# Final RMS-norm scaling shared between the Scalar and Vector engines, and the index-key projection on the Tensor engine split into two token halves

A Trainium2 kernel in raw Bass, reviewed for correctness before it was run.

## The reference

~~~python
import math
import jax, jax.numpy as jnp
from jax import lax
import numpy as np
D_MODEL = 2048
BATCH = 1
SEQ = 512
DEPTH = 1
RNN_WIDTH = D_MODEL // 2
RNN_BLOCKS = 16
RNN_BLOCK_DIM = RNN_WIDTH // RNN_BLOCKS
CONV_WIDTH = 4
LRU_C = 8.0
N_HEADS = 8
HEAD_DIM = 128
ATTN_WIDTH = N_HEADS * HEAD_DIM
IDX_HEADS = 16
IDX_DIM = 64
INDEX_TOPK_MAX = 256
Q_BLOCK = 64
D_FF = 4 * D_MODEL
NORM_EPS = 1e-6
SPLITS = (RNN_WIDTH, RNN_WIDTH, ATTN_WIDTH, ATTN_WIDTH, ATTN_WIDTH,
          IDX_HEADS * IDX_DIM, IDX_DIM, IDX_HEADS, D_MODEL, D_MODEL)
D_IN = sum(SPLITS)
SPLIT_OFFSETS = tuple(int(o) for o in np.cumsum(SPLITS)[:-1])
kernel_name = 'hybrid_rglru_dsa_gated_block'
def rms_norm(x, g):
    xf = x.astype(jnp.float32)
    y = xf * lax.rsqrt(jnp.mean(xf * xf, axis=-1, keepdims=True) + NORM_EPS)
    return (y * g.astype(jnp.float32)).astype(x.dtype)
def causal_depthwise_conv(x, w, b):
    S = x.shape[1]
    xp = jnp.pad(x, ((0, 0), (CONV_WIDTH - 1, 0), (0, 0)))
    y = b
    for j in range(CONV_WIDTH):
        y = y + w[j] * xp[:, j:j + S]
    return y
def block_diag_linear(x, w, b):
    B, S, C = x.shape
    xb = x.reshape(B, S, RNN_BLOCKS, RNN_BLOCK_DIM)
    y = jnp.einsum('bsnd,nde->bsne', xb, w).reshape(B, S, C)
    return y + b
def rg_lru(x, w_r, b_r, w_i, b_i, lam):
    xf = x.astype(jnp.float32)
    r = jax.nn.sigmoid(block_diag_linear(xf, w_r.astype(jnp.float32), b_r.astype(jnp.float32)))
    i = jax.nn.sigmoid(block_diag_linear(xf, w_i.astype(jnp.float32), b_i.astype(jnp.float32)))
    log_a = -LRU_C * r * jax.nn.softplus(-lam.astype(jnp.float32))
    a = jnp.exp(log_a)
    mult = jnp.sqrt(-jnp.expm1(2.0 * log_a))
    u = mult * i * xf
    def combine(left, right):
        a1, b1 = left
        a2, b2 = right
        return a1 * a2, a2 * b1 + b2
    _, h = lax.associative_scan(combine, (a, u), axis=1)
    return h.astype(x.dtype)
def dsa_sparse_attention(q, k, v, iq, ik, iw, slopes):
    B, S = q.shape[0], q.shape[1]
    n_keys = S
    topk = min(INDEX_TOPK_MAX, n_keys // 4)
    n_blocks = S // Q_BLOCK
    key_pos = jnp.arange(S, dtype=jnp.int32)
    idx_scale = IDX_DIM ** -0.5
    w_scale = IDX_HEADS ** -0.5
    attn_scale = HEAD_DIM ** -0.5
    def one_block(blk):
        start = blk * Q_BLOCK
        qb = lax.dynamic_slice_in_dim(q, start, Q_BLOCK, axis=1)
        iqb = lax.dynamic_slice_in_dim(iq, start, Q_BLOCK, axis=1)
        iwb = lax.dynamic_slice_in_dim(iw, start, Q_BLOCK, axis=1)
        q_pos = start + jnp.arange(Q_BLOCK, dtype=jnp.int32)
        logits = jnp.einsum('bqhd,bsd->bqhs', iqb, ik).astype(jnp.float32) * idx_scale
        index_score = jnp.einsum('bqhs,bqh->bqs', jax.nn.relu(logits),
                                 iwb.astype(jnp.float32) * w_scale)
        causal = key_pos[None, :] <= q_pos[:, None]
        index_score = jnp.where(causal[None], index_score, -jnp.inf)
        _, sel = lax.top_k(index_score, topk)
        k_sel = jax.vmap(lambda kk, ii: kk[ii])(k, sel)
        v_sel = jax.vmap(lambda vv, ii: vv[ii])(v, sel)
        s = jnp.einsum('bqhd,bqkhd->bhqk', qb, k_sel).astype(jnp.float32) * attn_scale
        dist = (q_pos[None, :, None] - sel).astype(jnp.float32)
        s = s - slopes[None, :, None, None] * dist[:, None]
        valid = sel <= q_pos[None, :, None]
        s = jnp.where(valid[:, None], s, -jnp.inf)
        p = jax.nn.softmax(s, axis=-1).astype(v.dtype)
        o = jnp.einsum('bhqk,bqkhd->bqhd', p, v_sel)
        return o.reshape(B, Q_BLOCK, N_HEADS * HEAD_DIM)
    out = lax.map(one_block, jnp.arange(n_blocks, dtype=jnp.int32))
    return out.transpose(1, 0, 2, 3).reshape(B, S, N_HEADS * HEAD_DIM)
def setup_inputs(seed: int = 0) -> dict:
    key = jax.random.key(seed)
    ks = jax.random.split(key, 20)
    f32 = jnp.float32
    def nrm(k, shape, fan_in):
        return jax.random.normal(k, shape, f32) * (fan_in ** -0.5)
    x = jax.random.normal(ks[0], (BATCH, SEQ, D_MODEL), f32)
    norm_mix_g = 1.0 + 0.02 * jax.random.normal(ks[1], (DEPTH, D_MODEL), f32)
    w_in = nrm(ks[2], (DEPTH, D_MODEL, D_IN), D_MODEL)
    conv_w = nrm(ks[3], (DEPTH, CONV_WIDTH, RNN_WIDTH), CONV_WIDTH)
    conv_b = 0.02 * jax.random.normal(ks[4], (DEPTH, RNN_WIDTH), f32)
    w_rg_r = nrm(ks[5], (DEPTH, RNN_BLOCKS, RNN_BLOCK_DIM, RNN_BLOCK_DIM), RNN_BLOCK_DIM)
    b_rg_r = 0.02 * jax.random.normal(ks[6], (DEPTH, RNN_WIDTH), f32)
    w_rg_i = nrm(ks[7], (DEPTH, RNN_BLOCKS, RNN_BLOCK_DIM, RNN_BLOCK_DIM), RNN_BLOCK_DIM)
    b_rg_i = 0.02 * jax.random.normal(ks[8], (DEPTH, RNN_WIDTH), f32)
    u = jax.random.uniform(ks[9], (DEPTH, RNN_WIDTH), f32, 0.9, 0.999)
    a0 = u ** (1.0 / LRU_C)
    lru_lambda = jnp.log(a0) - jnp.log1p(-a0)
    w_branch_rnn = nrm(ks[10], (DEPTH, RNN_WIDTH, D_MODEL), RNN_WIDTH)
    w_branch_attn = nrm(ks[11], (DEPTH, ATTN_WIDTH, D_MODEL), ATTN_WIDTH)
    w_out = nrm(ks[12], (DEPTH, D_MODEL, D_MODEL), D_MODEL)
    norm_mlp_g = 1.0 + 0.02 * jax.random.normal(ks[13], (DEPTH, D_MODEL), f32)
    w_mlp_up = nrm(ks[14], (DEPTH, D_MODEL, D_FF), D_MODEL)
    w_mlp_down = nrm(ks[15], (DEPTH, D_FF, D_MODEL), D_FF)
    norm_final_g = 1.0 + 0.02 * jax.random.normal(ks[16], (D_MODEL,), f32)
    return {'x': x, 'norm_mix_g': norm_mix_g, 'w_in': w_in, 'conv_w': conv_w,
            'conv_b': conv_b, 'w_rg_r': w_rg_r, 'b_rg_r': b_rg_r, 'w_rg_i': w_rg_i,
            'b_rg_i': b_rg_i, 'lru_lambda': lru_lambda, 'w_branch_rnn': w_branch_rnn,
            'w_branch_attn': w_branch_attn, 'w_out': w_out, 'norm_mlp_g': norm_mlp_g,
            'w_mlp_up': w_mlp_up, 'w_mlp_down': w_mlp_down, 'norm_final_g': norm_final_g}
def reference(x, norm_mix_g, w_in, conv_w, conv_b, w_rg_r, b_rg_r, w_rg_i, b_rg_i,
              lru_lambda, w_branch_rnn, w_branch_attn, w_out, norm_mlp_g,
              w_mlp_up, w_mlp_down, norm_final_g):
    B, S, _ = x.shape
    slopes = 2.0 ** (-8.0 * jnp.arange(1, N_HEADS + 1, dtype=jnp.float32) / N_HEADS)
    h = x
    for l in range(DEPTH):
        u = rms_norm(h, norm_mix_g[l])
        proj = u @ w_in[l]
        (rx, rgate, q, k, v, iq, ik, iw, gate_a, gate_b) = jnp.split(proj, SPLIT_OFFSETS, axis=-1)
        xc = causal_depthwise_conv(rx, conv_w[l], conv_b[l])
        ya = rg_lru(xc, w_rg_r[l], b_rg_r[l], w_rg_i[l], b_rg_i[l], lru_lambda[l]) * jax.nn.gelu(rgate)
        yb = dsa_sparse_attention(q.reshape(B, S, N_HEADS, HEAD_DIM),
                                  k.reshape(B, S, N_HEADS, HEAD_DIM),
                                  v.reshape(B, S, N_HEADS, HEAD_DIM),
                                  iq.reshape(B, S, IDX_HEADS, IDX_DIM), ik, iw, slopes)
        mixed = (jax.nn.sigmoid(gate_a) * (ya @ w_branch_rnn[l])
                 + jax.nn.sigmoid(gate_b) * (yb @ w_branch_attn[l]))
        h = h + mixed @ w_out[l]
        u = rms_norm(h, norm_mlp_g[l])
        h = h + jnp.square(jax.nn.relu(u @ w_mlp_up[l])) @ w_mlp_down[l]
    return rms_norm(h, norm_final_g)
_drawn_inputs = setup_inputs
def setup_inputs(seed=0):
    import zlib
    import numpy as np
    out = dict(_drawn_inputs(seed))
    spreads = {}
    factors = {'b_rg_r': 48.384, 'b_rg_i': 36.994, 'norm_mlp_g': 3.154, 'norm_final_g': 8.465}
    for name, (base, spread) in spreads.items():
        noise = np.random.default_rng([zlib.crc32(name.encode()), seed]).standard_normal(out[name].shape)
        drawn = base * np.exp(spread * noise) if base else spread * noise
        out[name] = __import__('jax').numpy.asarray(drawn.astype(out[name].dtype))
    for name, factor in factors.items():
        out[name] = (out[name] * factor).astype(out[name].dtype)
    return out
~~~

## The kernel before

This version passed the check below.

Parts that the change does not touch are left out, as marked.

~~~python
import numpy as np
import concourse.bass as bass
from concourse import mybir
F32 = mybir.dt.float32
F32R = mybir.dt.float32r
ACT = mybir.ActivationFunctionType
ALU = mybir.AluOpType
AX = mybir.AxisListType
P = 128
S = 512
D = 2048
RNN = D // 2
HEADS = 8
HD = 128
IDX_HEADS = 16
IDX_DIM = 64
D_FF = 4 * D
TOPK = min(256, S // 4)
LRU_C = 8.0
EPS = 1e-6
TT = S // P
KD = D // P
KR = RNN // P
PAD = 4
RXW = S + PAD
C_RX, C_RG, C_Q, C_K, C_V = 0, RNN, 2 * RNN, 3 * RNN, 4 * RNN
C_IQ = 5 * RNN
C_IK = C_IQ + IDX_HEADS * IDX_DIM
C_GA = C_IK + IDX_DIM + IDX_HEADS
C_GB = C_GA + D
IKW = IDX_DIM + IDX_HEADS
U_IQRX = 1
U_RG = U_IQRX + 16
U_GA = U_RG + 8
U_WR = U_GA + 16
U_HD = U_WR + 8
U_GB = U_HD + 24
U_WO = U_GB + 24
U_ML = U_WO + 16
MLP_GROUPS = 8
UNITS = U_ML + MLP_GROUPS * 16
B_IQRX = 1
B_RG = B_IQRX + 16
B_GA = B_RG + 8
B_WR = B_GA + 16
B_HD = B_WR + 16
B_GB = B_HD + 24
B_WO = B_GB + 32
B_ML = B_WO + 16
NEG = -3.0e38
CHUNK_W = [P * (t + 1) for t in range(TT)]
CHUNK_O = [sum(CHUNK_W[:t]) for t in range(TT)]
PACKED = sum(CHUNK_W)
PR_GMLP, PR_CW, PR_CB, PR_BR, PR_BI, PR_LAM = 0, 16, 48, 56, 64, 72
PR_ROWS = 80
LRU_DVE = ["conv0", "conv1", "conv2", "conv3", "asq", "var", "gated", "u", "scan", "y", "lo"]
LRU_ACT = ["r", "i", "a", "th", "mult", "hi"]
# ... lines 58 to 61 left out
class Semaphores:
    def __init__(self, nc):
        self.x_in = [nc.alloc_semaphore(f"x_in{t}") for t in range(TT)]
        self.gmix_in = nc.alloc_semaphore("gmix_in")
        self.ik_hi = nc.alloc_semaphore("ik_hi")
        self.ik_lo = nc.alloc_semaphore("ik_lo")
        self.iq_hi = nc.alloc_semaphore("iq_hi")
        self.kq_hi = nc.alloc_semaphore("kq_hi")
        self.fin_g = nc.alloc_semaphore("fin_g")
        self.fin_sum = nc.alloc_semaphore("fin_sum")
        self.par_in = nc.alloc_semaphore("par_in")
        self.g_in = nc.alloc_semaphore("g_in")
        self.ikd_in = nc.alloc_semaphore("ikd_in")
        self.bd_in = nc.alloc_semaphore("bd_in")
        self.h_in = nc.alloc_semaphore("h_in")
        self.out_st = nc.alloc_semaphore("out_st")
        self.ident_ok = nc.alloc_semaphore("ident_ok")
        self.zeros_ok = nc.alloc_semaphore("zeros_ok")
        self.mask_ok = nc.alloc_semaphore("mask_ok")
        self.par_t = nc.alloc_semaphore("par_t")
        self.par_ok = nc.alloc_semaphore("par_ok")
        self.lam_step = nc.alloc_semaphore("lam_step")
        self.x_ready = nc.alloc_semaphore("x_ready")
        self.xs_ready = nc.alloc_semaphore("xs_ready")
        self.ss_ready = nc.alloc_semaphore("ss_ready")
        self.root_table = nc.alloc_semaphore("root_table")
        self.rs_ready = nc.alloc_semaphore("rs_ready")
        self.feat_t = nc.alloc_semaphore("feat_t")
        self.feat_hi = nc.alloc_semaphore("feat_hi")
        self.feat_lo = nc.alloc_semaphore("feat_lo")
        self.hi_ready = nc.alloc_semaphore("hi_ready")
        self.lo_ready = nc.alloc_semaphore("lo_ready")
        self.quarter = nc.alloc_semaphore("quarter")
        self.drained = nc.alloc_semaphore("drained")
        self.iwt = nc.alloc_semaphore("iwt")
        self.iw_ok = nc.alloc_semaphore("iw_ok")
        self.idx_mm = nc.alloc_semaphore("idx_mm")
        self.relu_done = nc.alloc_semaphore("relu_done")
        self.acc_done = nc.alloc_semaphore("acc_done")
        self.topk_step = nc.alloc_semaphore("topk_step")
        self.sel_ok = nc.alloc_semaphore("sel_ok")
        self.lru_mm = nc.alloc_semaphore("lru_mm")
        self.lru_v = nc.alloc_semaphore("lru_v")
        self.lru_a = nc.alloc_semaphore("lru_a")
        self.scores_ready = nc.alloc_semaphore("scores_ready")
        self.biased = nc.alloc_semaphore("biased")
        self.negmax = nc.alloc_semaphore("negmax")
        self.exped = nc.alloc_semaphore("exped")
        self.recip = nc.alloc_semaphore("recip")
        self.normed = nc.alloc_semaphore("normed")
        self.p_t = nc.alloc_semaphore("p_t")
        self.pt_done = nc.alloc_semaphore("pt_done")
        self.v_t = nc.alloc_semaphore("v_t")
        self.vt_ok = nc.alloc_semaphore("vt_ok")
        self.av_ready = nc.alloc_semaphore("av_ready")
        self.yb_done = nc.alloc_semaphore("yb_done")
        self.yb_hi = nc.alloc_semaphore("yb_hi")
        self.yb_lo = nc.alloc_semaphore("yb_lo")
        self.mix_ok = nc.alloc_semaphore("mix_ok")
        self.mix_hi = nc.alloc_semaphore("mix_hi")
        self.mix_lo = nc.alloc_semaphore("mix_lo")
        self.ss2_ok = nc.alloc_semaphore("ss2_ok")
        self.rs2_ok = nc.alloc_semaphore("rs2_ok")
        self.mlp_hi = nc.alloc_semaphore("mlp_hi")
        self.mlp_sq = nc.alloc_semaphore("mlp_sq")
        self.mlp_lo = nc.alloc_semaphore("mlp_lo")
        self.fin_ss = nc.alloc_semaphore("fin_ss")
        self.fin_rs = nc.alloc_semaphore("fin_rs")
        self.fin_ok = nc.alloc_semaphore("fin_ok")
        self.raw_in = [nc.alloc_semaphore(f"raw_in{k}") for k in range(2)]
def hybrid_block(nc, x, g_mix, w_in, conv_w, conv_b, w_r, b_r, w_i, b_i, lam, w_br, w_ba, w_out,
                 g_mlp, w_up, w_down, g_fin, out):
    KB = 1024
    BASE = (nc.sbuf_base + 63) // 64 * 64
    def at(name, kb, shape, dt):
        return nc.alloc_sbuf_tensor_at(name, shape, dt, offset=BASE + int(kb * KB))
    raw = [at(f"raw{s}", 8 * s, [P, 2048], F32) for s in range(2)]
    whi = [at(f"whi{s}", 16 + 8 * s, [P, 2048], F32R) for s in range(2)]
    wlo = [at(f"wlo{s}", 32 + 8 * s, [P, 2048], F32R) for s in range(2)]
    uhi = at("uhi", 48, [P, KD, S], F32R)
    ulo = at("ulo", 80, [P, KD, S], F32R)
    mhi = at("mhi", 48, [P, KD, S], F32R)
    mlo = at("mlo", 80, [P, KD, S], F32R)
    vhi_b = at("vhi_b", 48, [P, KD // 2, S], F32R)
    vlo_b = at("vlo_b", 64, [P, KD // 2, S], F32R)
    hidhi = at("hidhi", 80, [P, 8, S], F32R)
    hidlo = at("hidlo", 96, [P, 8, S], F32R)
    R3, R4 = 112, 144
    xt = at("xt", R3, [P, TT, D], F32)
    iqhi = at("iqhi", R3, [P, 4, S], F32R)
    iqlo = at("iqlo", R3 + 8, [P, 4, S], F32R)
    ikhi = at("ikhi", R3 + 16, [P, S], F32R)
    iklo = at("iklo", R3 + 18, [P, S], F32R)
    score = at("score", R3 + 20, [P, PACKED - P], F32)
    work = at("work", R3 + 24.5, [P, PACKED - P], F32)
    dist = at("dist", R3 + 29, [P, S], F32)
    mix = at("mix", R3, [P, KD, S], F32)
    vhi_a = at("vhi_a", R3, [P, KD // 2, S], F32R)
    vlo_a = at("vlo_a", R3 + 16, [P, KD // 2, S], F32R)
    junk1 = at("junk1", R4, [P, D], F32)
    gmix = at("gmix", R4 + 16, [P, D], F32)
# ... lines 163 to 206 left out
    stream = [nc.alloc_psum_tensor(f"stream{b}", [P, S], F32) for b in range(4)]
    aux = [nc.alloc_psum_tensor(f"aux{b}", [P, S], F32) for b in range(4)]
# ... lines 209 to 234 left out
    def _(sp):
        def load(n, slot, dst, src):
            if not isinstance(n, int) or n >= 2:
                sp.wait_ge(s.lo_ready, n - 1)
            sp.dma_start(dst, src).then_inc(raw_in[slot], 16)
        def blocks(n, cols, src, k0=0, units=4):
            for j in range(units):
                load(n + j, (U_IQRX + j) % 2, four(raw[(U_IQRX + j) % 2]),
                     src[:, k0 + 4 * j:k0 + 4 * j + 4, cols])
        sp.wait_ge(s.x_in[1], 16)
        load(0, 0, raw[0][:, 0:KD * IKW].rearrange("p (k n) -> p k n", k=KD),
             w_in_k[:, :, C_IK:C_IK + IKW])
        sp.wait_ge(s.x_in[TT - 1], 16)
        for i in range(2):
            blocks(U_IQRX + 8 * i, bass.ds(C_IQ + 512 * i, 512), w_in_k)
            blocks(U_IQRX + 8 * i + 4, bass.ds(C_RX + 512 * i, 512), w_in_k)
        with sp.Fori(0, 2) as i:
            blocks(U_RG + 4 * i, bass.ds(C_RG + 512 * i, 512), w_in_k)
        with sp.Fori(0, 4) as i:
            blocks(U_GA + 4 * i, bass.ds(C_GA + 512 * i, 512), w_in_k)
        with sp.Fori(0, 4) as i:
            blocks(U_WR + 2 * i, bass.ds(512 * i, 512), w_br_k, units=2)
        with sp.Fori(0, 4) as p:
            for j, c in enumerate((C_K, C_K, C_Q, C_Q, C_V, C_V)):
                slot = (U_HD + j) % 2
                load(U_HD + 6 * p + j, slot, eight(raw[slot]),
                     w_in_k[:, 8 * (j % 2):8 * (j % 2) + 8, bass.ds(c + 256 * p, 256)])
        with sp.Fori(0, 4) as i:
            blocks(U_GB + 6 * i, bass.ds(C_GB + 512 * i, 512), w_in_k)
            blocks(U_GB + 6 * i + 4, bass.ds(256 * (2 * i), 512), w_ba_k, units=2)
        with sp.Fori(0, 4) as i:
            blocks(U_WO + 4 * i, bass.ds(512 * i, 512), w_out_k)
        with sp.Fori(0, MLP_GROUPS) as g:
            for b in range(2):
                blocks(U_ML + 16 * g + 4 * b, bass.ds(1024 * g + 512 * b, 512), w_up_k)
            for c in range(4):
                for kh in range(2):
                    j = 8 + 2 * c + kh
                    slot = (U_ML + j) % 2
                    load(U_ML + 16 * g + j, slot, four(raw[slot]),
                         w_down_k[:, bass.ds(8 * g + 4 * kh, 4), 512 * c:512 * c + 512])
        for t in range(TT):
            sp.wait_ge(s.fin_ok, 2 * t + 2)
            sp.dma_start(out_t[:, t], h[:, t]).then_inc(s.out_st, 16)
        sp.wait_ge(s.out_st, 16 * TT)
    @block.gpsimd
    def _(pool):
        pool.memset(ident[:], 0.0).then_inc(s.zeros_ok, 1)
        pool.memset(bd[:], 0.0).then_inc(s.zeros_ok, 1)
        pool.memset(eps, EPS).then_inc(s.zeros_ok, 1)
        for hh in range(HEADS):
            pool.memset(slopes[:, hh:hh + 1], 2.0 ** (-8.0 * (hh + 1) / HEADS)).then_inc(s.zeros_ok, 1)
        pool.wait_ge(s.zeros_ok, 3)
        pool.affine_select(out=ident[:], in_=ident[:], compare_op=ALU.not_equal, fill=1.0, base=0,
                           pattern=[[-1, P]], channel_multiplier=1).then_inc(s.ident_ok, 1)
        def load_bd(i):
            for j in range(2):
                for g, w in enumerate((w_r, w_i)):
                    for b in range(2):
                        pool.dma_start(bd[64 * b:64 * b + 64, j, g, 64 * b:64 * b + 64],
                                       w[0, bass.ds(4 * i + 2 * j + b, 1)].rearrange("a d e -> (a d) e")
                                       ).then_inc(s.bd_in, 16)
        load_bd(0)
        pool.wait_ge(s.feat_t, KD)
        pool.wait_ge(s.xs_ready, TT)
        pool.iota(dist[:], [[1, S]], base=0, channel_multiplier=-1,
                  allow_small_or_imprecise_dtypes=True).then_inc(s.mask_ok, 1)
        pool.memset(score[:], 0.0).then_inc(s.mask_ok, 1)
# ... lines 303 to 311 left out
        with pool.Fori(1, 4) as i:
            pool.wait_ge(s.lru_mm, 2 * i)
            load_bd(i)
        pool.wait_ge(s.quarter, 4 * U_WO)
        pool.wait_ge(s.mix_ok, 16)
        for i in range(4):
# ... lines 318 to 323 left out
        for c in range(3):
            for t in range(TT):
                pool.wait_ge(s.fin_ss, TT * c + t + 1)
                v = h[:, t, 512 * c:512 * c + 512]
                pool.tensor_tensor(v, v, gfin[:, 512 * c:512 * c + 512], ALU.mult).then_inc(s.fin_g, 1)
    @block.scalar
    def _(act):
# ... lines 331 to 339 left out
        def hi(n, slot, landed, width=2048):
            act.wait_ge(raw_in[slot], 16 * landed)
            if not isinstance(n, int) or n >= 2:
                act.wait_ge(s.quarter, 4 * n - 4)
            nc.scalar.copy(whi[slot][:, 0:width], raw[slot][:, 0:width]).then_inc(s.hi_ready, 1)
        def next_hi(base, per, i, j):
# ... lines 346 to 354 left out
        for t in range(TT):
# ... lines 356 to 359 left out
            act.wait_ge(s.ss_ready, t + 1)
            nc.scalar.activation(ss1[:, t:t + 1], ss1[:, t:t + 1], ACT.Sqrt, bias=eps, scale=1.0 / D).then_inc(s.rs_ready, 1)
            if t:
                u_hi_part(t - 1)
# ... lines 364 to 367 left out
        act.wait_ge(s.lam_step, 2)
        nc.scalar.activation(sp_t[:, 1], sp_t[:, 0], ACT.Exp, scale=-1.0).then_inc(s.lam_step, 1)
        hi(1, 1, 1)
        act.wait_ge(s.quarter, 4)
        act.wait_ge(s.feat_lo, KD)
        nc.scalar.copy(ikw[0:IKW, :], stream[0][0:IKW, :]).then_inc(s.drained, 1)
        act.wait_ge(s.drained, 1)
        act.dma_start(ikd[IDX_DIM:2 * IDX_DIM, :], ikw[0:IDX_DIM, :]).then_inc(s.ikd_in, 16)
        nc.scalar.copy(ikhi[0:IDX_DIM, :], ikw[0:IDX_DIM, :]).then_inc(s.ik_hi, 1)
        act.wait_ge(s.iwt, 1)
        nc.scalar.activation(iwq[:], aux[0][:, 0:(TT - 1) * IKW].rearrange("p (t c) -> p t c", t=TT - 1)[:, :, IDX_DIM:IKW],
                             ACT.Copy, scale=IDX_DIM ** -0.5 * IDX_HEADS ** -0.5).then_inc(s.iw_ok, 1)
        act.wait_ge(s.ikd_in, 16)
        nc.scalar.copy(ikhi[IDX_DIM:P, :], ikd[IDX_DIM:P, :]).then_inc(s.ik_hi, 1)
# ... lines 382 to 389 left out
        with act.Fori(0, 2) as i:
            for j in range(8):
                next_hi(U_IQRX, 8, i, j)
                for q in range(4):
                    if j == 3:
                        act.wait_ge(s.quarter, 4 * (U_IQRX + 3) + q + 1 + 32 * i)
                        nc.scalar.copy(iqhi[:, q], stream[q][:]).then_inc(s.iq_hi, 1)
                    if j == 7:
                        act.wait_ge(s.quarter, 4 * (U_IQRX + 7) + q + 1 + 32 * i)
                        nc.scalar.copy(rx[:, bass.ds(4 * i + q, 1), PAD:RXW].rearrange("p a n -> p (a n)"), stream[q][:]).then_inc(s.drained, 1)
                    if j >= 4 and q < 3:
                        relu_step(i, 3 * (j - 4) + q)
        with act.Fori(0, 2) as i:
            for j in range(4):
                next_hi(U_RG, 4, i, j)
            for q in range(4):
                act.wait_ge(s.quarter, 4 * (U_RG + 3) + q + 1 + 16 * i)
                nc.scalar.activation(rg[:, bass.ds(4 * i + q, 1)].rearrange("p a n -> p (a n)"), stream[q][:], ACT.Gelu_apprx_tanh).then_inc(s.drained, 1)
        act.wait_ge(s.lam_step, 23)
        act.wait_ge(s.sel_ok, 3)
        with act.Fori(0, 4) as i:
# ... lines 411 to 417 left out
            for j in range(2):
                act.wait_ge(s.lru_a, lru_act(i, "r", j))
                nc.scalar.activation(lru["aa"][:, j], lru["rr"][:, j], ACT.Exp, scale=nsp8[:, bass.ds(2 * i + j, 1)]).then_inc(s.lru_a, 1)
            for j in range(2):
                nc.scalar.activation(lru["th"][:, j], lru["rr"][:, j], ACT.Tanh, scale=sp8[:, bass.ds(2 * i + j, 1)]).then_inc(s.lru_a, 1)
            next_hi(U_GA, 4, i, 2)
            for j in range(2):
# ... lines 425 to 430 left out
            for q in range(4):
                act.wait_ge(s.quarter, 4 * (U_GA + 3) + q + 1 + 16 * i)
                nc.scalar.activation(mix[:, bass.ds(4 * i + q, 1)].rearrange("p a n -> p (a n)"), stream[q][:], ACT.Sigmoid).then_inc(s.drained, 1)
        with act.Fori(0, 4) as i:
            next_hi(U_WR, 2, i, 0)
# ... lines 436 to 451 left out
        def yb_copy(p, j):
            act.wait_ge(s.av_ready, 2 * p + j + 1)
            dst = yb[:, 2 * p + j] if isinstance(p, int) else yb[:, bass.ds(2 * p + j, 1)].rearrange("p a n -> p (a n)")
            nc.scalar.copy(dst, bank[5 + j][:]).then_inc(s.yb_done, 1)
        def head_hi(p, j, dst, scale):
            for m in range(2):
                act.wait_ge(s.quarter, 4 * (U_HD + j) + 2 * m + 2 + 24 * p)
                nc.scalar.activation(dst[:, m], stream[m][:], ACT.Copy, scale=scale).then_inc(s.kq_hi, 1)
        def heads(p, lag):
            next_hi(U_HD, 6, p, 0)
# ... lines 462 to 481 left out
        def gate_b(i, first, last):
# ... lines 483 to 497 left out
            for q in range(4):
                act.wait_ge(s.quarter, 4 * (U_GB + 3) + q + 1 + 24 * i)
                nc.scalar.activation(gb[:, q], stream[q][:], ACT.Sigmoid).then_inc(s.drained, 1)
            next_hi(U_GB, 6, i, 4)
            if last:
# ... lines 503 to 513 left out
        def v_hi_part(c0):
            for c in range(c0, c0 + 4):
                act.wait_ge(s.feat_t, KD + c + 1)
                nc.scalar.activation(v_hi[c], aux[c % 4][:], ACT.Copy,
                                     scale=par[:, PR_GMLP + c:PR_GMLP + c + 1]).then_inc(s.feat_hi, 1)
        with act.Fori(0, 3) as i:
            for j in range(4):
# ... lines 521 to 526 left out
        next_hi(U_WO, 4, 3, 3)
        act.wait_ge(s.quarter, 4 * U_ML)
        v_hi_part(8)
        def mlp(g, first, last):
            for b in range(2):
# ... lines 532 to 540 left out
                            nc.scalar.activation(junk2[:], h[:, t], ACT.Square,
                                                 accum_out=ss2[:, t:t + 1]).then_inc(s.ss2_ok, 1)
                for q in range(4):
                    act.wait_ge(s.quarter, 4 * (U_ML + 4 * b + 3) + q + 1 + 64 * g)
                    nc.scalar.activation(relu_h[:, q], stream[q][:], ACT.Relu).then_inc(s.drained, 1)
                for q in range(4):
                    act.wait_ge(s.mlp_sq, 8 * g + 4 * b + q + 1)
                    nc.scalar.copy(hidhi[:, 4 * b + q], sq_h[:, q]).then_inc(s.mlp_hi, 1)
            for c in range(4):
                for kh in range(2):
                    j = 8 + 2 * c + kh
                    if not (last and j == 15):
                        next_hi(U_ML, 16, g, j)
                if last:
                    for t in range(TT):
                        act.wait_ge(s.drained, B_ML + 24 * g + 8 + 4 * c + t + 1)
                        if c or t:
                            act.wait_ge(s.fin_ss, 4 * c + t)
                        nc.scalar.activation(finjunk[:], h[:, t, 512 * c:512 * c + 512], ACT.Square,
                                             accum_out=sq3[:, t, c:c + 1]).then_inc(s.fin_ss, 1)
                        if c == 3:
                            act.wait_ge(s.fin_sum, t + 1)
                            nc.scalar.activation(ss3[:, t:t + 1], ss3[:, t:t + 1], ACT.Sqrt, bias=eps,
                                                 scale=1.0 / D).then_inc(s.fin_rs, 1)
        mlp(0, True, False)
        with act.Fori(1, MLP_GROUPS - 1) as g:
            mlp(g, False, False)
        mlp(MLP_GROUPS - 1, False, True)
    @block.vector
    def _(dve):
        V = nc.vector
        def lo(n, slot, width=2048):
            dve.wait_ge(s.hi_ready, n + 1)
            V.tensor_tensor(wlo[slot][:, 0:width], raw[slot][:, 0:width], whi[slot][:, 0:width].bitcast(F32),
                            ALU.subtract).then_inc(s.lo_ready, 1)
        def next_lo(base, per, i, j):
            b = base + j + 1
            lo(b + per * i, b % 2)
        def u_lo_part(t):
            for k in range(4):
                dve.wait_ge(s.feat_hi, 4 * t + k + 1)
                part = ulo[:, 4 * k:4 * k + 4, P * t:P * t + P]
                V.tensor_tensor(part, aux[k][:].rearrange("p (c n) -> p c n", c=4),
                                uhi[:, 4 * k:4 * k + 4, P * t:P * t + P].bitcast(F32),
                                ALU.subtract).then_inc(s.feat_lo, 1)
        for t in range(TT):
            dve.wait_ge(s.rs_ready, t + 1)
            V.reciprocal(rs1[:, t:t + 1], ss1[:, t:t + 1]).then_inc(s.x_ready, 1)
            dve.wait_ge(s.x_ready, t + 1)
            dve.wait_ge(s.gmix_in, 16)
            V.scalar_tensor_tensor(out=xt[:, t], in0=xt[:, t], scalar=rs1[:, t:t + 1], in1=gmix[:],
                                   op0=ALU.mult, op1=ALU.mult).then_inc(s.xs_ready, 1)
            if t:
                u_lo_part(t - 1)
        lo(0, 0, KD * IKW)
        u_lo_part(TT - 1)
        dve.wait_ge(s.par_ok, 1)
        la = par[:, PR_LAM:PR_LAM + 8]
        n_lam = [0]
        def lam_op(ins):
            n_lam[0] += 1
            ins.then_inc(s.lam_step, 1)
            dve.wait_ge(s.lam_step, n_lam[0])
        lam_op(V.tensor_scalar(sp_t[:, 0], la, -1.0, None, ALU.mult))
        lam_op(V.tensor_tensor(sp_t[:, 0], sp_t[:, 0], la, ALU.max))
        lo(1, 1)
        n_lam[0] += 1
        dve.wait_ge(s.lam_step, 3)
        lam_op(V.tensor_scalar(sp_t[:, 2], sp_t[:, 1], 2.0, None, ALU.add))
        lam_op(V.reciprocal(sp_t[:, 3], sp_t[:, 2]))
        lam_op(V.tensor_tensor(sp_t[:, 1], sp_t[:, 1], sp_t[:, 3], ALU.mult))
# ... lines 612 to 716 left out
        with dve.Fori(0, 4) as i:
            next_lo(U_WR, 2, i, 0)
            next_lo(U_WR, 2, i, 1)
            for q in range(4):
                m = mix[:, bass.ds(4 * i + q, 1)].rearrange("p a n -> p (a n)")
                dve.wait_ge(s.quarter, 4 * (U_WR + 1) + q + 1 + 8 * i)
                V.tensor_tensor(m, stream[q][:], m, ALU.mult).then_inc(s.drained, 1)
        place = [(3, 384), (4, 0), (3, 0), (2, 0)]
        def soft(H, j):
# ... lines 726 to 737 left out
        def quotient(H, j):
# ... lines 739 to 741 left out
            for t in range(TT):
                o, n = CHUNK_O[t], CHUNK_W[t]
                V.tensor_scalar(sm[:, j, o:o + n], sm[:, j, o:o + n], sminv[:, 4 * j + t:4 * j + t + 1], None,
                                ALU.mult).then_inc(s.normed, 1)
        def kq_lo(p, first, hi_t, lo_t, scale):
            for m in range(2):
                dve.wait_ge(s.kq_hi, first + m + 1 + 4 * p)
# ... lines 749 to 751 left out
        with dve.Fori(0, 4) as p:
# ... lines 753 to 764 left out
            for m in range(2):
                dve.wait_ge(s.quarter, 4 * (U_HD + 5) + 2 * m + 2 + 24 * p)
                V.tensor_copy(vf[:, m], stream[m][:]).then_inc(s.drained, 1)
        def gate_b(i, first, last):
            for j in range(3):
# ... lines 770 to 782 left out
            for q in range(4):
                m = mix[:, 4 * i + q] if isinstance(i, int) else \
                    mix[:, bass.ds(4 * i + q, 1)].rearrange("p a n -> p (a n)")
                if q >= 2:
                    dve.wait_ge(s.mix_ok, 4 * i + q - 1)
                dve.wait_ge(s.quarter, 4 * (U_GB + 5) + q + 1 + 24 * i)
                V.tensor_tensor(ga_tmp[:, q % 2], stream[q][:], gb[:, q], ALU.mult).then_inc(s.drained, 1)
                dve.wait_ge(s.drained, B_GB + 4 + q + 1 + 8 * i)
                V.tensor_tensor(m, m, ga_tmp[:, q % 2], ALU.add).then_inc(s.mix_ok, 1)
# ... lines 792 to 798 left out
        def v_lo_part(c0):
            for c in range(c0, c0 + 4):
                dve.wait_ge(s.feat_hi, KD + c + 1)
                V.scalar_tensor_tensor(out=v_lo[c], in0=aux[c % 4][:], scalar=par[:, PR_GMLP + c:PR_GMLP + c + 1],
                                       in1=v_hi[c].bitcast(F32), op0=ALU.mult, op1=ALU.subtract).then_inc(s.feat_lo, 1)
        def out_sums(i):
            dve.wait_ge(s.h_in, 16 * i + 16)
            for t in range(TT):
                v = h[:, t, bass.ds(512 * i, 512)]
                dve.wait_ge(s.quarter, 4 * (U_WO + 3) + t + 1 + 16 * i)
                V.tensor_tensor(v, stream[t][:], v, ALU.add).then_inc(s.drained, 1)
        with dve.Fori(0, 3) as i:
            for j in range(4):
# ... lines 812 to 821 left out
        def mlp(g, first, last):
# ... lines 823 to 838 left out
                V.reciprocal(rs2, ss2).then_inc(s.rs2_ok, 1)
                dve.wait_ge(s.rs2_ok, 2)
            for c in range(4):
                for kh in range(2):
                    j = 8 + 2 * c + kh
                    if not (last and j == 15):
                        next_lo(U_ML, 16, g, j)
                for t in range(TT):
                    v = h[:, t, 512 * c:512 * c + 512]
                    dve.wait_ge(s.quarter, 4 * (U_ML + 9 + 2 * c) + t + 1 + 64 * g)
                    V.scalar_tensor_tensor(out=v, in0=stream[t][:], scalar=rs2[:, t:t + 1], in1=v,
                                           op0=ALU.mult, op1=ALU.add).then_inc(s.drained, 1)
                    if last and c == 3:
                        last_norm(t)
        def last_norm(t):
            dve.wait_ge(s.fin_ss, 12 + t + 1)
            V.tensor_reduce(ss3[:, t:t + 1], sq3[:, t], AX.X, ALU.add).then_inc(s.fin_sum, 1)
            dve.wait_ge(s.fin_rs, t + 1)
            V.reciprocal(rs3[:, t:t + 1], ss3[:, t:t + 1]).then_inc(s.x_ready, 1)
            dve.wait_ge(s.x_ready, TT + t + 1)
            dve.wait_ge(s.g_in, 16)
            V.scalar_tensor_tensor(out=h[:, t, 1536:D], in0=h[:, t, 1536:D], scalar=rs3[:, t:t + 1],
                                   in1=gfin[:, 1536:D], op0=ALU.mult, op1=ALU.mult).then_inc(s.fin_ok, 1)
            dve.wait_ge(s.fin_g, 8 + t + 1)
            V.tensor_scalar(h[:, t, 0:1536], h[:, t, 0:1536], rs3[:, t:t + 1], None,
                            ALU.mult).then_inc(s.fin_ok, 1)
        mlp(0, True, False)
        with dve.Fori(1, MLP_GROUPS - 1) as g:
            mlp(g, False, False)
        mlp(MLP_GROUPS - 1, False, True)
    @block.tensor
    def _(pe):
        T = nc.tensor
        PE_ONLY = [pe.engine]
        def loop(a, b):
            return nc.Fori(a, b, engines=PE_ONLY, hint_back_edge=True)
        def products(dst, pairs, first, last):
            n = len(pairs)
            for k, (ah, al, bh, bl) in enumerate(pairs):
                T.matmul(dst, ah, bh, start=first and k == 0, stop=False)
                T.matmul(dst, ah, bl, start=False, stop=False)
                ins = T.matmul(dst, al, bh, start=False, stop=last and k == n - 1)
            return ins
        def all_four(d):
            return [d - 4 + m + 1 for m in range(4)]
        def feature_unit(n, slot, hi_t, lo_t, k0, first, last, free):
            pe.wait_ge(s.lo_ready, n + 1)
            wh, wl = four(whi[slot]), four(wlo[slot])
            for m in range(4):
                if first and free is not None:
                    pe.wait_ge(s.drained, free[m])
                c = slice(P * m, P * m + P)
                products(stream[m][:], [(wh[:, k, c], wl[:, k, c], hi_t[k0 + k], lo_t[k0 + k])
                                        for k in range(4)], first, last).then_inc(s.quarter, 1)
                yield m
        def token_unit(n, slot, hi_t, lo_t, k0, first, last, free):
            pe.wait_ge(s.lo_ready, n + 1)
            wh, wl = four(whi[slot]), four(wlo[slot])
            for t in range(TT):
                if first:
                    pe.wait_ge(s.drained, free + t + 1)
                c = slice(P * t, P * t + P)
                products(stream[t][:], [(hi_t[k0 + k][:, c], lo_t[k0 + k][:, c], wh[:, k], wl[:, k])
                                        for k in range(4)], first, last).then_inc(s.quarter, 1)
        def feature_block(base, i, per, off, units, hi_t, lo_t, free, after=()):
            for j in range(units):
                for _ in feature_unit(base + off + j + per * i, (base + off + j) % 2, hi_t, lo_t, 4 * j,
                                      j == 0, j == units - 1, free):
                    pass
                if j < len(after):
                    after[j]()
        def turn_h(c0):
            for c in range(c0, c0 + 4):
                pe.wait_ge(s.feat_lo, KD + max(c - 3, 0))
                for t in range(TT):
                    ins = T.transpose(aux[c % 4][:, P * t:P * t + P], h[:, t, P * c:P * c + P], ident[:])
                ins.then_inc(s.feat_t, 1)
        pe.wait_ge(s.ident_ok, 1)
        for t in range(TT):
            pe.wait_ge(s.xs_ready, t + 1)
            for k in range(4):
                if t:
                    pe.wait_ge(s.feat_lo, 4 * (t - 1) + k + 1)
                for c in range(4 * k, 4 * k + 4):
                    ins = T.transpose(aux[k][:, P * (c % 4):P * (c % 4) + P], xt[:, t, P * c:P * c + P], ident[:])
                ins.then_inc(s.feat_t, 1)
        pe.wait_ge(s.par_in, 16 * 6)
        T.transpose(bank[3][:, 0:PR_ROWS], par_rows[:], ident[0:PR_ROWS, 0:PR_ROWS]).then_inc(s.par_t, 1)
        pe.wait_ge(s.lo_ready, 1)
        pe.wait_ge(s.feat_lo, KD)
        wh = whi[0][:, 0:KD * IKW].rearrange("p (k n) -> p k n", k=KD)
        wl = wlo[0][:, 0:KD * IKW].rearrange("p (k n) -> p k n", k=KD)
        for q in range(4):
            products(stream[0][0:IKW, :], [(wh[:, k], wl[:, k], u_hi[k], u_lo[k]) for k in range(4 * q, 4 * q + 4)],
                     q == 0, q == 3).then_inc(s.quarter, 1)
        pe.wait_ge(s.drained, 1)
        for t in range(1, TT):
            ins = T.transpose(aux[0][:, IKW * (t - 1):IKW * t], ikw[0:IKW, P * t:P * t + P], ident[0:IKW, 0:IKW])
        ins.then_inc(s.iwt, 1)
        def idx_step(i, st):
            j, t = st // 3, 1 + st % 3
            for hh in range(2):
                b = 2 * (st % 2) + hh
                r = slice(IDX_DIM * hh, IDX_DIM * hh + IDX_DIM)
                pe.wait_ge(s.relu_done, 24 * i + 2 * st + hh + 1)
                c, n = slice(P * t, P * t + P), CHUNK_W[t]
                products(aux[b][:, 0:n], [(iqhi[r, j, c], iqlo[r, j, c], ikhi[r, 0:n], iklo[r, 0:n])],
                         True, True).then_inc(s.idx_mm, 1)
        with loop(0, 2) as i:
            n = U_IQRX + 8 * i
            pe.wait_ge(s.drained, B_IQRX + 8 * i)
            feature_block(U_IQRX, i, 8, 0, 4, u_hi, u_lo, None)
            pe.wait_ge(s.ik_lo, 2)
            pe.wait_ge(s.iw_ok, 1)
            for j in range(4, 8):
                for q in feature_unit(n + j, (U_IQRX + j) % 2, u_hi, u_lo, 4 * (j - 4), j == 4, j == 7,
                                      all_four(B_IQRX + 4 + 8 * i)):
                    if q < 3:
                        if j == 4 and q == 0:
                            pe.wait_ge(s.drained, B_IQRX + 4 + 8 * i)
                        idx_step(i, 3 * (j - 4) + q)
        with loop(0, 2) as i:
            feature_block(U_RG, i, 4, 0, 4, u_hi, u_lo, all_four(B_RG + 4 * i))
        with loop(0, 4) as i:
            def lru_gates():
                pe.wait_ge(s.bd_in, 128 * i + 128)
                for j in range(2):
                    pe.wait_ge(s.lru_v, lru_dve(i, "conv3", j))
                    T.matmul(aux[2 * j][:], bd[:, j, 0], lru["xc"][:, j], start=True, stop=True)
                    T.matmul(aux[2 * j + 1][:], bd[:, j, 1], lru["xc"][:, j], start=True,
                             stop=True).then_inc(s.lru_mm, 1)
            feature_block(U_GA, i, 4, 0, 4, u_hi, u_lo, all_four(B_GA + 4 * i), [lru_gates])
        pe.wait_ge(s.lru_v, lru_dve(1, "lo", 1))
        with loop(0, 4) as i:
            feature_block(U_WR, i, 2, 0, 2, ya_hi, ya_lo, all_four(B_WR + 4 * i),
                          [lambda: pe.wait_ge(s.lru_v, lru_dve(3, "lo", 1))])
        def pair_unit(n, slot, half, free):
            pe.wait_ge(s.lo_ready, n + 1)
            wh, wl = eight(whi[slot]), eight(wlo[slot])
            for m in range(2):
                if half == 0:
                    pe.wait_ge(s.drained, free + m + 1)
                c = slice(P * m, P * m + P)
                for k0 in (0, 4):
                    products(stream[m][:], [(wh[:, k, c], wl[:, k, c], u_hi[8 * half + k], u_lo[8 * half + k])
                                            for k in range(k0, k0 + 4)],
                             half == 0 and k0 == 0, half == 1 and k0 == 4).then_inc(s.quarter, 1)
        place = [(3, 384), (4, 0), (3, 0), (2, 0)]
        def head_scores(p):
# ... lines 988 to 1074 left out
        def mlp(g, first):
# ... lines 1076 to 1079 left out
            def after1():
                pe.wait_ge(s.feat_lo, KD + 12)
            def after2():
                pe.wait_ge(s.feat_lo, 2 * KD)
            for b in range(2):
                feature_block(U_ML, g, 16, 4 * b, 4, v_hi, v_lo, all_four(d + 4 * b),
                              [after0, after1, after2] if first and b == 0 else ())
            for c in range(4):
                for kh in range(2):
                    j = 8 + 2 * c + kh
                    pe.wait_ge(s.mlp_lo, 8 * g + 4 * kh + 4)
                    token_unit(U_ML + 16 * g + j, (U_ML + j) % 2, hid_hi, hid_lo, 4 * kh, kh == 0, kh == 1,
                               d + 4 + 4 * c)
        pe.wait_ge(s.feat_lo, KD + 8)
        mlp(0, True)
        with loop(1, MLP_GROUPS) as g:
            mlp(g, False)
    block.__exit__(None, None, None)
INPUTS = ["x", "norm_mix_g", "w_in", "conv_w", "conv_b", "w_rg_r", "b_rg_r", "w_rg_i", "b_rg_i", "lru_lambda",
          "w_branch_rnn", "w_branch_attn", "w_out", "norm_mlp_g", "w_mlp_up", "w_mlp_down", "norm_final_g"]
def kernel(**inputs):
# ... lines 1101 to 1104 left out
    for name in INPUTS:
        a = np.ascontiguousarray(inputs[name])
        arrays[f"in_{name}"] = a
        args.append(nc.dram_tensor(f"in_{name}", a.shape, F32, kind="ExternalInput").ap())
    args.append(nc.dram_tensor("out", (1, S, D), F32, kind="ExternalOutput").ap())
# ... lines 1110 to 1112 left out
~~~

## The change

The change shortens two serial stretches, one at each end of the kernel. In the final norm, the Scalar engine scales columns 0 to 1023 of each token tile by the reciprocal root while the Vector engine scales the remaining columns. A new semaphore, `fin_half`, makes the store wait for both engines. In the index-key projection, the Tensor engine computes tokens 0 to 255 as soon as their split features exist, then tokens 256 to 511, so the first half overlaps the conversion of the last token tile.

~~~diff
--- before.py
+++ after.py
@@ -127,8 +127,9 @@
         self.mlp_lo = nc.alloc_semaphore("mlp_lo")
         self.fin_ss = nc.alloc_semaphore("fin_ss")
         self.fin_rs = nc.alloc_semaphore("fin_rs")
         self.fin_ok = nc.alloc_semaphore("fin_ok")
+        self.fin_half = nc.alloc_semaphore("fin_half")
         self.raw_in = [nc.alloc_semaphore(f"raw_in{k}") for k in range(2)]
 def hybrid_block(nc, x, g_mix, w_in, conv_w, conv_b, w_r, b_r, w_i, b_i, lam, w_br, w_ba, w_out,
                  g_mlp, w_up, w_down, g_fin, out):
     KB = 1024
@@ -274,8 +275,9 @@
                     load(U_ML + 16 * g + j, slot, four(raw[slot]),
                          w_down_k[:, bass.ds(8 * g + 4 * kh, 4), 512 * c:512 * c + 512])
         for t in range(TT):
             sp.wait_ge(s.fin_ok, 2 * t + 2)
+            sp.wait_ge(s.fin_half, t + 1)
             sp.dma_start(out_t[:, t], h[:, t]).then_inc(s.out_st, 16)
         sp.wait_ge(s.out_st, 16 * TT)
     @block.gpsimd
     def _(pool):
@@ -561,8 +563,12 @@
                         if c == 3:
                             act.wait_ge(s.fin_sum, t + 1)
                             nc.scalar.activation(ss3[:, t:t + 1], ss3[:, t:t + 1], ACT.Sqrt, bias=eps,
                                                  scale=1.0 / D).then_inc(s.fin_rs, 1)
+                            act.wait_ge(s.fin_g, 8 + t + 1)
+                            act.wait_ge(s.x_ready, TT + t + 1)
+                            nc.scalar.activation(h[:, t, 0:1024], h[:, t, 0:1024], ACT.Copy,
+                                                 scale=rs3[:, t:t + 1]).then_inc(s.fin_half, 1)
         mlp(0, True, False)
         with act.Fori(1, MLP_GROUPS - 1) as g:
             mlp(g, False, False)
         mlp(MLP_GROUPS - 1, False, True)
@@ -859,9 +865,9 @@
             dve.wait_ge(s.g_in, 16)
             V.scalar_tensor_tensor(out=h[:, t, 1536:D], in0=h[:, t, 1536:D], scalar=rs3[:, t:t + 1],
                                    in1=gfin[:, 1536:D], op0=ALU.mult, op1=ALU.mult).then_inc(s.fin_ok, 1)
             dve.wait_ge(s.fin_g, 8 + t + 1)
-            V.tensor_scalar(h[:, t, 0:1536], h[:, t, 0:1536], rs3[:, t:t + 1], None,
+            V.tensor_scalar(h[:, t, 1024:1536], h[:, t, 1024:1536], rs3[:, t:t + 1], None,
                             ALU.mult).then_inc(s.fin_ok, 1)
         mlp(0, True, False)
         with dve.Fori(1, MLP_GROUPS - 1) as g:
             mlp(g, False, False)
@@ -924,14 +930,17 @@
                 ins.then_inc(s.feat_t, 1)
         pe.wait_ge(s.par_in, 16 * 6)
         T.transpose(bank[3][:, 0:PR_ROWS], par_rows[:], ident[0:PR_ROWS, 0:PR_ROWS]).then_inc(s.par_t, 1)
         pe.wait_ge(s.lo_ready, 1)
-        pe.wait_ge(s.feat_lo, KD)
         wh = whi[0][:, 0:KD * IKW].rearrange("p (k n) -> p k n", k=KD)
         wl = wlo[0][:, 0:KD * IKW].rearrange("p (k n) -> p k n", k=KD)
-        for q in range(4):
-            products(stream[0][0:IKW, :], [(wh[:, k], wl[:, k], u_hi[k], u_lo[k]) for k in range(4 * q, 4 * q + 4)],
-                     q == 0, q == 3).then_inc(s.quarter, 1)
+        for half in range(2):
+            pe.wait_ge(s.feat_lo, 8 * half + 8)
+            c = slice(256 * half, 256 * half + 256)
+            for q in range(2):
+                products(stream[0][0:IKW, c], [(wh[:, k], wl[:, k], u_hi[k][:, c], u_lo[k][:, c])
+                                               for k in range(8 * q, 8 * q + 8)],
+                         q == 0, q == 1).then_inc(s.quarter, 1)
         pe.wait_ge(s.drained, 1)
         for t in range(1, TT):
             ins = T.transpose(aux[0][:, IKW * (t - 1):IKW * t], ikw[0:IKW, P * t:P * t + P], ident[0:IKW, 0:IKW])
         ins.then_inc(s.iwt, 1)
~~~

## The check

The check is the build for the chip, then a run in the instruction-level simulator with its race detector on. The run must end, and the outputs must be finite and agree with the reference within bounds. The ways it can end:

A. it passes
B. a data race: two accesses to the same memory (SBUF, PSUM or DRAM) that nothing orders, a PSUM bank conflict among them
C. a semaphore race: a wait that different increments can meet, or an increment or clear that is not ordered with a wait and can change what the wait sees
D. deadlock or hang: instructions wait on each other for ever, whether the build finds the cycle, the simulator stops, or the run times out
E. NaN or inf turns up in an output or on the way
F. wrong values: finite, but they differ from the reference by more than the check allows
G. a read of memory that was never written or still holds another tile's data, or an access out of bounds
H. the build refuses the kernel: no space, an operand or instruction that the hardware rules do not allow, or a check of the builder such as low-precision accumulation
I. the chip stops the program with an error

## The review, before the run

**Projection: counts.** `u_lo_part(t)` adds four to `feat_lo`. Value 8 therefore means tiles 0 and 1 (columns 0:256) are finished, and 16 means all four are.
- The waits `8 * half + 8` give 8 and 16, matching slices 0:256 and 256:512.
- DVE waits on `feat_hi` before each low part, so `feat_lo` also covers ACT's writes to `uhi`.
- The PE already waited for 12 in its transpose loop, so the first wait is met at once.
- `lo_ready >= 1` still covers `whi[0]` and `wlo[0]`.

**Projection: overlap.** During half 0, ACT and DVE may still be writing `uhi` and `ulo` at `P * t:P * t + P` with t=3, columns 384:512. The PE reads columns 0:256.
- The bytes are disjoint. The writes are strided over four k rows, however, so their bounding spans enclose the PE's reads.
- Only a detector that compares spans instead of elements would object. This place deserves the least trust.

**Projection: PSUM.** Both halves write `stream[0]`, while DVE and ACT are reading `aux[k]` and the parameter bank, which are other banks.
- Half 1's `start` clears the written-bits of the whole bank over those quadrants, as the Trainium skill's PSUM page states, but leaves the data.
- Half 0's group is closed by then: 8 pairs for q=0 and 8 for q=1, with `start` only on the first matmul. Nothing accumulates there afterwards.
- The old kernel's `place` list likewise puts two regions, (3, 384) and (3, 0), in one bank.

**Projection: later uses.** `quarter` still rises by four for unit 0.
- ACT's copy waits for `quarter` 4 and for `feat_lo` KD.
- `hi(2)` waits for `4 * n - 4` = 4, so `whi[0]` is not overwritten while it is being read.
- The transposes into `aux[0]` follow `feat_lo` 16, so DVE's last read of that bank is over.
- Shapes agree: output [80, 256], moving [128, 256], stationary [128, 80]. `token_unit` already slices its feature lists with `[:, c]`.

**Final norm: who writes `h`.** Pool multiplies chunks c=0..2 in order, c outer and t inner. `fin_g >= 8 + t + 1` therefore means all three chunks of tile t are done.
- ACT waits for exactly that before touching 0:1024.
- DVE keeps the same wait for 1024:1536, and its first instruction takes 1536:2048.
- The three ranges are disjoint and cover 2048 columns.
- The Square reads of chunks 0 and 1 ended long before: ACT waits on `fin_ss` `4 * c + t`, and Pool waited on it too.

**Final norm: `rs3`.** `x_ready` has TT increments from the first norm and one per `last_norm(t)`, all from DVE in order. `TT + t + 1` therefore means `rs3[:, t]` is written. Later reciprocals write other columns.

**Final norm: deadlock.** For each t, ACT's Square feeds `fin_ss`, ACT's Sqrt feeds `fin_rs`, and DVE's reciprocal feeds `x_ready`, after which ACT scales.
- DVE never waits on `fin_half`.
- Pool's wait of `fin_ss` 8 + t + 1 is already met when ACT reaches c=3.
- ACT's wait for the next tile's `drained` depends on DVE leaving `last_norm(t)`, which needs only Pool and increments ACT has already made.
- The weight conversions for j up to 14 come before this loop, so the PE is not starved.

**Final norm: store.** `fin_ok` gives two per tile and `fin_half` one. SP waits for `2 * t + 2` and `t + 1`, so each DMA of `h[:, t]` follows every writer. `fin_half` has a single source, so no other increment can satisfy its wait.

**Legality and numerics.** `ACT.Copy` with a [P, 1] scale is already used in `v_hi_part`. The in-place output has the same addresses and dtype as its input. The multiply is still fp32, and the projection sums the same products in the same order per element. One more semaphore stays below the 256 on the core, of which some are reserved.

Chances: A 90, B 5, C 1, D 1, E 0.5, F 1, G 0.5, H 1, I 0.

Forecast: A

## The result

The version passed the check.

## Which parts matter

Each of these was run through the same check:

- the change without its part at lines 565 to 565 (from `mlp(0, True, False)`) of the kernel before: deadlocked ("DeadlockException: Deadlock detected! / simulate(): machine quiescent with 5 timeline(s) still parked — deadlock: /   core 0 I-568: parked on SemWait { wait: SyncWait { sync_type: semaphore, id: 170, ant_name: Some("fin_half"), wait_mode: sem_ge_imm, wait_value: Some(1), wait_reg: None }, receive_overhead_ns: 0 }")
- the change without its part at lines 928 to 933 (from `pe.wait_ge(s.feat_lo, KD)`) of the kernel before: passed the check

## Why

**Final norm, writers of `h`.** Three engines write `h[:, t]` near the end.
- Pool multiplies chunks c=0..2 by `gfin`, c outer and t inner, one `fin_g` increment each. Tile t's third chunk is therefore increment 8 + t + 1.
- ACT scales 0:1024 after `act.wait_ge(s.fin_g, 8 + t + 1)`. DVE keeps the same wait before its 1024:1536 multiply. DVE's first instruction takes 1536:2048.
- The ranges are disjoint and cover all 2048 columns.
- ACT's columns are only chunks 0 and 1, which are done at 4 + t + 1. Its wait is stricter than the data need, and harmless: Pool's c=2 work waits only for squares that ACT issued earlier.

**Final norm, the scale.** `act.wait_ge(s.x_ready, TT + t + 1)` counts past the four increments of the first norm. A wait of `t + 1` would already have been met by then, and ACT could have read `rs3` before its reciprocal (not run).

**Final norm, order on ACT.** For tile t, ACT first issues the Square that raises `fin_ss`, then the Sqrt that raises `fin_rs`, and only then waits on `x_ready`.
- DVE, in `last_norm(t)`, waits for `fin_ss`, then `fin_rs`, then issues the reciprocal that raises `x_ready`. Everything it needs stands earlier in ACT's code.
- Had the new waits stood before the Sqrt, ACT would have stopped at `x_ready` with the Sqrt behind it. DVE would have stopped at `fin_rs`, ahead of its reciprocal, and neither could move (not run).

**Store.** SP now waits for two `fin_ok` and one `fin_half` per tile, so the DMA follows all three scalings.
- The run without the ACT part decides how tightly these are paired. It stopped with a timeline parked on `fin_half`, wait value 1, which is SP's wait at t=0.
- ACT's new instruction is the only increment of that semaphore.
- That run does not show what happens if SP's wait is dropped. By the code, `fin_ok` alone would then leave ACT's write unordered with the DMA (not run).

**Projection, features.** Each `u_lo_part` adds four to `feat_lo`, so the waits of 8 and 16 cover columns 0:256 and 256:512.
- The PE has already waited for 12 in the transposes of the last token tile, so the first wait is redundant and the second carries the weight.
- At 12 in place of 16, half 1 would read columns 384:512 without waiting for DVE's writes (not run).
- During half 0, tile 3's writes land in columns 384:512 of the same k rows. The bytes differ, and the race detector reported nothing.

**Projection, accumulation.** Both halves use `stream[0]`. Half 0 runs all sixteen k pairs and closes its group before half 1's `start`.
- The Trainium skill's PSUM page says such a start clears the written-bits over the bank in the written quadrants but not the data, so half 0's finished sums stay.
- With q as the outer loop and half as the inner, half 1's start would clear the bits of an open group, and half 0's next matmul would overwrite its partial sum (not run).
- Four `quarter` increments remain, so the later `4 * n - 4` counts stay right.

**What the runs settle.** The version without the PE part also passed, so the final-norm part does not depend on the PE part; the PE part was not run alone. No run weakened a single wait, so the role of each rests on reading. Parts of the kernel are not printed, and no timing is shown.

## On a chip

Half 0's result must survive half 1's `start` in the same PSUM bank; the Trainium skill's PSUM page reports, as measured on trn2, that only bits are cleared, so this should carry over. Whether the new overlaps save time on a chip rests on nothing shown, and no run on a chip is shown.

## The review in hindsight

The forecast was right. The deciding steps were the per-tile order of Square, Sqrt, reciprocal and scaling in the deadlock paragraph, the count `fin_g >= 8 + t + 1`, and the observation that half 0's group is closed before half 1 starts. The remark that `fin_half` has a single source matches the deadlock seen when ACT's part is left out.

The place given least trust, strided writes whose spans enclose the PE's reads, drew no report from the detector.

The review's account of ACT's `fin_g` wait was right; it left unsaid that columns 0:1024 need only chunks 0 and 1, so the wait is stricter than necessary. One point was loose: the review cited the `place` list as support for two regions in one bank; the list names regions, but the printed part does not show how their groups open and close. The argument from the closed group was enough without it.

## What to carry to other kernels

When an engine takes over part of another engine's write, pair the new semaphore's increment with the consumer's wait: the run without the increment deadlocked on exactly that wait. When a matmul result is split by columns within one PSUM bank, finish one accumulation group before the next group's `start`, or give `start` only to the first matmul issued there, because a start clears the written-bits of the whole bank in the quadrants its output touches.
